# Expert gate and up projections split into two consecutive matmul passes, with their weight loads, semaphores and consumers re-keyed to match

A Trainium2 kernel in raw Bass, reviewed for correctness before it was run.

## The reference

~~~python
import math
import jax, jax.numpy as jnp
from jax import lax
import numpy as np
D_MODEL = 1024
BATCH = 1
SEQ = 256
DEPTH = 2
N_MIXERS = 2
GRID_W = 64
S5_WIDTH = D_MODEL // 2
S5_GROUP = 16
S5_STATE = 64
S5_GROUPS = S5_WIDTH // S5_GROUP
DT_MIN = 1e-3
DT_MAX = 1e-1
N_HEADS = 16
HEAD_DIM = D_MODEL // N_HEADS
WIN_ROWS_MAX = 8
WIN_COLS = 16
Q_COL_BLOCK = 16
COL_BAND = Q_COL_BLOCK + WIN_COLS
N_COL_BLOCKS = GRID_W // Q_COL_BLOCK
N_GROUPS = 4
EXPERTS_PER_GROUP = 8
TOP_K_IN_GROUP = 2
EXPERT_FF = D_MODEL // 4
PLE_DIM = 256
N_S5_LAYERS = (DEPTH + 1) // 2
N_NAT_LAYERS = DEPTH // 2
RMS_EPS = 1e-6
MASK_VALUE = -1e30
kernel_name = "hybrid_s5_natten_hmoe_encoder"
def _rmsnorm(x, g):
    xf = x.astype(jnp.float32)
    y = xf * lax.rsqrt(jnp.mean(xf * xf, axis=-1, keepdims=True) + RMS_EPS)
    return (y * g.astype(jnp.float32)).astype(x.dtype)
def _ssm_combine(left, right):
    a_l, b_l = left
    a_r, b_r = right
    return a_r * a_l, a_r * b_l + b_r
def _s5_mixer(h, w_in, lam_re, lam_im, log_dt, b_re, b_im, c_re, c_im, d_skip, w_out):
    bsz, seq, _ = h.shape
    f32 = jnp.float32
    u = (h @ w_in).astype(f32)
    ug = u.reshape(bsz, seq, S5_GROUPS, S5_GROUP)
    y = d_skip.astype(f32) * u
    for direction, reverse in ((0, False), (1, True)):
        lam = lax.complex(lam_re[direction].astype(f32), lam_im[direction].astype(f32))
        dt = jnp.exp(log_dt[direction].astype(f32))[:, None]
        lam_bar = jnp.exp(lam * dt)
        b = lax.complex(b_re[direction].astype(f32), b_im[direction].astype(f32))
        c = lax.complex(c_re[direction].astype(f32), c_im[direction].astype(f32))
        b_bar = ((lam_bar - 1.0) / lam)[..., None] * b
        bu = jnp.einsum('gph,blgh->blgp', b_bar, ug)
        a = jnp.broadcast_to(lam_bar, bu.shape)
        _, states = lax.associative_scan(_ssm_combine, (a, bu), axis=1, reverse=reverse)
        y = y + jnp.einsum('ghp,blgp->blgh', c, states).real.reshape(bsz, seq, S5_WIDTH)
    act = jax.nn.gelu(y).astype(h.dtype)
    val, gate = jnp.split(act @ w_out, 2, axis=-1)
    return val * jax.nn.sigmoid(gate)
def _nat_mixer(h, w_qkv, q_norm, k_norm, rpb, w_o):
    bsz, seq, _ = h.shape
    rows = seq // GRID_W
    kh = min(WIN_ROWS_MAX, rows)
    qkv = (h @ w_qkv).reshape(bsz, seq, 3, N_HEADS, HEAD_DIM)
    q = _rmsnorm(qkv[:, :, 0], q_norm).astype(jnp.float32)
    k = _rmsnorm(qkv[:, :, 1], k_norm).astype(jnp.float32)
    v = qkv[:, :, 2]
    qg = q.reshape(bsz, rows, GRID_W, N_HEADS, HEAD_DIM)
    kg = k.reshape(bsz, rows, GRID_W, N_HEADS, HEAD_DIM)
    vg = v.reshape(bsz, rows, GRID_W, N_HEADS, HEAD_DIM)
    q_cols = np.arange(N_COL_BLOCKS)[:, None] * Q_COL_BLOCK + np.arange(Q_COL_BLOCK)[None, :]
    band_start = np.clip(np.arange(N_COL_BLOCKS) * Q_COL_BLOCK - WIN_COLS // 2, 0, GRID_W - COL_BAND)
    band_cols = band_start[:, None] + np.arange(COL_BAND)[None, :]
    win_start = np.clip(q_cols - WIN_COLS // 2, 0, GRID_W - WIN_COLS)
    rel_c = band_cols[:, None, :] - q_cols[:, :, None]
    col_mask = jnp.asarray((band_cols[:, None, :] >= win_start[:, :, None])
                           & (band_cols[:, None, :] < win_start[:, :, None] + WIN_COLS))
    col_idx = jnp.asarray(np.clip(rel_c + WIN_COLS - 1, 0, 2 * WIN_COLS - 2))
    band_cols_j = jnp.asarray(band_cols)
    rpb_f = rpb.astype(jnp.float32)
    scale = 1.0 / math.sqrt(HEAD_DIM)
    def row_fn(r):
        rs = jnp.clip(r - kh // 2, 0, rows - kh)
        q_row = lax.dynamic_index_in_dim(qg, r, axis=1, keepdims=False)
        q_blk = q_row.reshape(bsz, N_COL_BLOCKS, Q_COL_BLOCK, N_HEADS, HEAD_DIM)
        k_rows = lax.dynamic_slice_in_dim(kg, rs, kh, axis=1)
        v_rows = lax.dynamic_slice_in_dim(vg, rs, kh, axis=1)
        k_band = k_rows[:, :, band_cols_j]
        v_band = v_rows[:, :, band_cols_j]
        s = jnp.einsum('bjqhd,brjchd->bhjqrc', q_blk, k_band) * scale
        row_idx = rs + jnp.arange(kh) - r + (WIN_ROWS_MAX - 1)
        bias = rpb_f[:, row_idx][:, :, col_idx]
        s = s + jnp.transpose(bias, (0, 2, 3, 1, 4))[None]
        s = jnp.where(col_mask[None, None, :, :, None, :], s, MASK_VALUE)
        prob = jax.nn.softmax(s.reshape(s.shape[:4] + (kh * COL_BAND,)), axis=-1)
        prob = prob.reshape(s.shape).astype(v.dtype)
        o = jnp.einsum('bhjqrc,brjchd->bjqhd', prob, v_band)
        return o.reshape(bsz, GRID_W, N_HEADS, HEAD_DIM)
    out = lax.map(row_fn, jnp.arange(rows))
    out = jnp.moveaxis(out, 0, 1).reshape(bsz, seq, D_MODEL)
    return out @ w_o
def _hier_moe(h, w_group, b_group, w_expert, b_expert, w_gate, w_up, w_down):
    bsz, seq, d = h.shape
    t = h.reshape(bsz * seq, d)
    g_logits = (t @ w_group + b_group).astype(jnp.float32)
    g_prob = jax.nn.softmax(g_logits, axis=-1)
    g_val, g_idx = lax.top_k(g_prob, 1)
    e_logits = (t @ w_expert + b_expert).astype(jnp.float32).reshape(-1, N_GROUPS, EXPERTS_PER_GROUP)
    chosen = jnp.take_along_axis(e_logits, g_idx[:, :, None], axis=1)[:, 0]
    e_prob = jax.nn.softmax(chosen, axis=-1)
    e_val, e_idx = lax.top_k(e_prob, TOP_K_IN_GROUP)
    e_val = e_val / jnp.sum(e_val, axis=-1, keepdims=True)
    within = jnp.sum(jax.nn.one_hot(e_idx, EXPERTS_PER_GROUP, dtype=jnp.float32) * e_val[..., None], axis=1)
    combine = (jax.nn.one_hot(g_idx[:, 0], N_GROUPS, dtype=jnp.float32)[:, :, None]
               * g_val[:, :, None] * within[:, None, :]).astype(h.dtype)
    y = jnp.zeros_like(t)
    for g in range(N_GROUPS):
        a = jnp.einsum('td,edf->tef', t, w_gate[g])
        u = jnp.einsum('td,edf->tef', t, w_up[g])
        act = jax.nn.silu(a) * u * combine[:, g, :, None]
        y = y + jnp.einsum('tef,efd->td', act, w_down[g])
    return y.reshape(bsz, seq, d)
def setup_inputs(seed: int = 0) -> dict:
    key = jax.random.key(seed)
    ks = jax.random.split(key, 32)
    f32 = jnp.float32
    def nrm(k, shape, scale):
        return jax.random.normal(k, shape, f32) * scale
    n_idx = jnp.arange(S5_STATE, dtype=f32)
    s5_shape = (N_S5_LAYERS, 2, S5_GROUPS, S5_STATE)
    inp = {}
    inp["x"] = nrm(ks[0], (BATCH, SEQ, D_MODEL), 1.0)
    inp["p"] = nrm(ks[1], (DEPTH, BATCH, SEQ, PLE_DIM), 1.0)
    inp["norm_mix"] = 1.0 + nrm(ks[2], (DEPTH, D_MODEL), 0.01)
    inp["norm_ffn"] = 1.0 + nrm(ks[3], (DEPTH, D_MODEL), 0.01)
    inp["norm_ple"] = 1.0 + nrm(ks[4], (DEPTH, D_MODEL), 0.01)
    inp["s5_w_in"] = nrm(ks[5], (N_S5_LAYERS, D_MODEL, S5_WIDTH), D_MODEL ** -0.5)
    inp["s5_lam_re"] = -0.5 + nrm(ks[6], s5_shape, 0.01)
    inp["s5_lam_im"] = math.pi * n_idx + nrm(ks[7], s5_shape, 0.01)
    inp["s5_log_dt"] = jax.random.uniform(ks[8], (N_S5_LAYERS, 2, S5_GROUPS), f32,
                                          math.log(DT_MIN), math.log(DT_MAX))
    b_scale = (2.0 * S5_GROUP) ** -0.5
    inp["s5_b_re"] = nrm(ks[9], s5_shape + (S5_GROUP,), b_scale)
    inp["s5_b_im"] = nrm(ks[10], s5_shape + (S5_GROUP,), b_scale)
    c_shape = (N_S5_LAYERS, 2, S5_GROUPS, S5_GROUP, S5_STATE)
    inp["s5_c_re"] = nrm(ks[11], c_shape, 0.5 ** 0.5)
    inp["s5_c_im"] = nrm(ks[12], c_shape, 0.5 ** 0.5)
    inp["s5_d"] = nrm(ks[13], (N_S5_LAYERS, S5_WIDTH), 1.0)
    inp["s5_w_out"] = nrm(ks[14], (N_S5_LAYERS, S5_WIDTH, 2 * D_MODEL), S5_WIDTH ** -0.5)
    inp["nat_w_qkv"] = nrm(ks[15], (N_NAT_LAYERS, D_MODEL, 3 * D_MODEL), D_MODEL ** -0.5)
    inp["nat_q_norm"] = 1.0 + nrm(ks[16], (N_NAT_LAYERS, HEAD_DIM), 0.01)
    inp["nat_k_norm"] = 1.0 + nrm(ks[17], (N_NAT_LAYERS, HEAD_DIM), 0.01)
    inp["nat_rpb"] = nrm(ks[18], (N_NAT_LAYERS, N_HEADS, 2 * WIN_ROWS_MAX - 1, 2 * WIN_COLS - 1), 0.02)
    inp["nat_w_o"] = nrm(ks[19], (N_NAT_LAYERS, D_MODEL, D_MODEL), D_MODEL ** -0.5)
    inp["moe_w_group"] = nrm(ks[20], (DEPTH, D_MODEL, N_GROUPS), D_MODEL ** -0.5)
    inp["moe_b_group"] = nrm(ks[21], (DEPTH, N_GROUPS), 0.01)
    inp["moe_w_expert"] = nrm(ks[22], (DEPTH, D_MODEL, N_GROUPS * EXPERTS_PER_GROUP), D_MODEL ** -0.5)
    inp["moe_b_expert"] = nrm(ks[23], (DEPTH, N_GROUPS * EXPERTS_PER_GROUP), 0.01)
    e_shape = (DEPTH, N_GROUPS, EXPERTS_PER_GROUP)
    inp["moe_w_gate"] = nrm(ks[24], e_shape + (D_MODEL, EXPERT_FF), D_MODEL ** -0.5)
    inp["moe_w_up"] = nrm(ks[25], e_shape + (D_MODEL, EXPERT_FF), D_MODEL ** -0.5)
    inp["moe_w_down"] = nrm(ks[26], e_shape + (EXPERT_FF, D_MODEL), EXPERT_FF ** -0.5)
    inp["ple_w_proj"] = nrm(ks[27], (DEPTH, PLE_DIM, D_MODEL), PLE_DIM ** -0.5)
    inp["ple_w_gate"] = nrm(ks[28], (DEPTH, D_MODEL, D_MODEL), D_MODEL ** -0.5)
    return inp
def reference(x, p, norm_mix, norm_ffn, norm_ple,
              s5_w_in, s5_lam_re, s5_lam_im, s5_log_dt, s5_b_re, s5_b_im,
              s5_c_re, s5_c_im, s5_d, s5_w_out,
              nat_w_qkv, nat_q_norm, nat_k_norm, nat_rpb, nat_w_o,
              moe_w_group, moe_b_group, moe_w_expert, moe_b_expert,
              moe_w_gate, moe_w_up, moe_w_down,
              ple_w_proj, ple_w_gate):
    for i in range(DEPTH):
        j = i // N_MIXERS
        h = _rmsnorm(x, norm_mix[i])
        if i % N_MIXERS == 0:
            x = x + _s5_mixer(h, s5_w_in[j], s5_lam_re[j], s5_lam_im[j], s5_log_dt[j],
                              s5_b_re[j], s5_b_im[j], s5_c_re[j], s5_c_im[j],
                              s5_d[j], s5_w_out[j])
        else:
            x = x + _nat_mixer(h, nat_w_qkv[j], nat_q_norm[j], nat_k_norm[j],
                               nat_rpb[j], nat_w_o[j])
        h = _rmsnorm(x, norm_ffn[i])
        x = x + _hier_moe(h, moe_w_group[i], moe_b_group[i], moe_w_expert[i], moe_b_expert[i],
                          moe_w_gate[i], moe_w_up[i], moe_w_down[i])
        gate = jax.nn.sigmoid(_rmsnorm(x, norm_ple[i]) @ ple_w_gate[i])
        x = x + gate * (p[i] @ ple_w_proj[i])
    return x
_drawn_inputs = setup_inputs
def setup_inputs(seed=0):
    import zlib
    import numpy as np
    out = dict(_drawn_inputs(seed))
    spreads = {}
    factors = {'norm_ple': 8.0,
     's5_lam_re': 7.021,
     'nat_q_norm': 6.581,
     'nat_k_norm': 8.0,
     'nat_rpb': 28.957,
     'moe_b_group': 8.0,
     'moe_b_expert': 3.981}
    for name, (base, spread) in spreads.items():
        noise = np.random.default_rng([zlib.crc32(name.encode()), seed]).standard_normal(out[name].shape)
        drawn = base * np.exp(spread * noise) if base else spread * noise
        out[name] = __import__('jax').numpy.asarray(drawn.astype(out[name].dtype))
    for name, factor in factors.items():
        out[name] = (out[name] * factor).astype(out[name].dtype)
    return out
~~~

## The kernel before

This version passed the check below.

Parts that the change does not touch are left out, as marked.

~~~python
import math
from contextlib import ExitStack
import concourse.bass as bass
from concourse import mybir
F32 = mybir.dt.float32
F32R = mybir.dt.float32r
U32 = mybir.dt.uint32
I32 = mybir.dt.int32
ALU = mybir.AluOpType
ACT = mybir.ActivationFunctionType
AX = mybir.AxisListType
P = 128
D = 1024
T = 256
TT = T // P
KD = D // P
EPS = 1e-6
SG, SH, SP_ = 32, 16, 64
SW = SG * SH
L = 8
NC_ = T // L
NH, HD, GW, ROWS = 16, 64, 64, 4
NPR = NH // 2
QC, BC = 16, 32
NB_ = GW // QC
BAND = (0, 8, 24, 32)
UDC = 63
WR, WC = 8, 16
MASKV = -1e30
NG, EG = 4, 8
NE = NG * EG
FF = 256
CAP = 64
GE = 4
GS = GE * CAP
NQ = NE // GE
NP = NE // 2
MAGIC = 12582912.0
TWO_PI_HI = 6.28125
TWO_PI_LO = 2 * math.pi - 6.28125
TURN = 6.2831850
# ... lines 42 to 45 left out
def program(nc, I, out):
    ctx = ExitStack()
    with ctx:
        sems = {}
        def S(name):
            if name not in sems:
                sems[name] = ctx.enter_context(nc.semaphore(name))
# ... lines 53 to 92 left out
        A_H = A0 + 8192
        hhi = at("hhi", [P, TT, KD, P], F32R, A_H)
        hlo = at("hlo", [P, TT, KD, P], F32R, A_H + 8192)
        A_XG = A_H + 16384
# ... lines 97 to 100 left out
        A_HI = A_XG + 32768
        A_O = A_HI + 32768
# ... lines 103 to 109 left out
        A_S = A_O + 8192
# ... lines 111 to 114 left out
        A_W = A_S + 2048 + 4096
# ... lines 116 to 118 left out
        A_R = A_W + 5632
        RS = 6144
        assert A_R + 4 * RS * 4 <= 229368
        ring = [at(f"ring{s}", [P, RS], F32, A_R + s * RS * 4) for s in range(4)]
        ring += [at(f"ring{4 + s}", [P, RS], F32, A_XG + 16384 + s * RS * 4) for s in range(2)]
        S_OV = 5
        PS = ctx.enter_context(nc.psum_tensor("PS", [P, 8, 512], F32))
        ubias = nc.dram_tensor("ubias", (NH, ROWS * UDC * ROWS), F32, kind="Internal").ap()
        ud = nc.dram_tensor("ud", (SW, T), F32, kind="Internal").ap()
        def kp(w, k):
            return w.rearrange("(p k) n -> p k n", k=k)
        items = []
        def item(s, *parts):
            items.append((s, parts))
            return len(items) - 1
        IT = {}
        IT["w_in"] = item(0, (0, I["s5_w_in"][0].rearrange("(k p) n -> p k n", p=P)))
        wo_s5 = I["s5_w_out"][0].rearrange("(k p) n -> p k n", p=P)
        IT["w_out"] = [item(0, (0, wo_s5[:, :, 0:D])), item(1, (0, wo_s5[:, :, D:2 * D]))]
        moe_item = []
        def moe_items(i, order_):
            moe_item.append(len(items))
            for e in range(NE):
                g, j = divmod(e, EG)
# ... lines 143 to 146 left out
        def by_rows(ap, r):
            return ap.rearrange("(r t c) n -> r c t n", r=ROWS, t=TT)[r]
        def ple_items(i, s0):
            wg = I["ple_w_gate"][i].rearrange("(k p) n -> p k n", p=P)
# ... lines 151 to 153 left out
            c = item((s0 + 2) % 4, (0, wg[:, :, 512:1024]))
            return (a, b, c)
        moe_items(0, (2, 3, 0, 1, 4, 5))
        IT["ple"] = [ple_items(0, 0)]
# ... lines 158 to 161 left out
        moe_items(1, (3, 0, 4, 5, 1, 2))
        IT["ple"].append(ple_items(1, 1))
        prev, nth, last, cnt = [], [], {}, {}
        for n, (s, _) in enumerate(items):
            prev.append(last.get(s))
            last[s] = n
            cnt[s] = cnt.get(s, 0) + 1
            nth.append(cnt[s])
        dense = [IT["ple"][0][0], IT["ple"][0][2]] + IT["qkv"] + [IT["ple"][1][0], IT["ple"][1][2]]
        done = {IT["w_in"]: ("s5_T", 3)}
        done.update({n: ("glu_done", 4) for n in IT["w_out"]})
        for i in range(2):
            done.update({moe_item[i] + e: ("d_done", 2 * (NP * i + e // 2) + 2) for e in range(NE)})
            done.update({n: ("split_done", 4 * dense.index(n if n in dense else IT["ple"][i][0]) + 4)
                         for n in IT["ple"][i]})
        done.update({n: ("split_done", 4 * dense.index(n) + 4) for n in IT["qkv"]})
        done.update({n: ("wo_done", c + 3) for c, n in enumerate(IT["wo"])})
        loaded = [S(f"slot_loaded{s}") for s in range(6)]
        down_loaded = [S(f"down_loaded{s}") for s in range(6)]
        later = [S(f"later_loaded{s}") for s in range(6)]
        nth_moe, cnt_ = {}, {}
        for i in range(2):
            for e in range(NE):
                s_ = items[moe_item[i] + e][0]
                cnt_[s_] = cnt_.get(s_, 0) + 1
                nth_moe[moe_item[i] + e] = cnt_[s_]
        def arrived(eng, n):
            eng.wait_ge(loaded[items[n][0]], 80 * nth[n])
        def later_arrived(eng, n):
            eng.wait_ge(later[items[n][0]], 32 * nth_moe[n])
        IN_HALVES = (3, 4, NP - 1)
        def in_halves(n):
            return (n - moe_item[0 if n < moe_item[1] else 1]) // 2 in IN_HALVES
        def down_arrived(eng, n):
            eng.wait_ge(down_loaded[items[n][0]], 16 * nth_moe[n])
        GBANK = (0, 1, 2, 3, 6, 7, 0, 1)
        SEEN = NE + 2
        def blocks(i, e, part):
            return SEEN * i + (2 * part + e + 1 if e < 2 else e + 3)
        V_BANK = (0, 5, 0, 2)
        block = ctx.enter_context(nc.Block())
        GD = (2, 3, 4)
        NI = {0: 0, 2: 1, 3: 2, 5: 3}
        x_part = (S("glu_used"), S("wo_used"))
        O1 = A_R + RS * 4
        A_T = A_R + 2 * RS * 4
        s5W = at("s5W", [P, 2, SG, L, SH], F32, A_XG)
        s5V = at("s5V", [P, 2, SG, L, SH], F32, A_HI)
        s5WT = at("s5WT", [P, SG, 2, P], F32, A_T)
        tmp = [at(f"tmp{n}", [P, SG // 2, L, SH], F32, A_T + 32768 + 8192 * n) for n in range(2)]
        s5T = [at("s5T0", [P, SG, P], F32, A_T + 32768), at("s5T1", [P, SG, P], F32, A_T)]
# ... lines 213 to 246 left out
        RX = A_W
# ... lines 248 to 285 left out
        V_OF = ((vt, 0), (vb, 0), (vb, 1), (vt, 1))
# ... lines 287 to 310 left out
        oo = at("oo", [CAP, D], F32, A_H + 1024)
        slu = at("slu", [CAP, FF], F32, A_H + 5120)
        wso = at("wso", [CAP, 1], F32, A_H + 6144)
        acto = at("acto", [CAP, FF], F32, A_H + 6176)
        actTo = at("actTo", [P, 2, CAP], F32, A_H + 7200)
        oe = at("oe", [P, 1], F32, A_H + 8320)
# ... lines 317 to 321 left out
        NOV = (T // CAP - 1) * NE
# ... lines 323 to 331 left out
        SB = (0, 1, 6)
        def load_router(eng, i):
# ... lines 334 to 336 left out
            eng.dma_start(rbias[:, 0:NE], bc(I["moe_b_expert"][i], 0, P)).then_inc(S("router_loaded"), 16)
        def seq(eng, sem):
            n = [0]
            def link(ins):
                n[0] += 1
                ins.then_inc(sem, 1)
                eng.wait_ge(sem, n[0])
            return link
        NB = 4
        def store(eng, n, rows):
            c, t = divmod(n, 2)
            cs = slice(512 * c, 512 * c + 512)
            eng.wait_ge(S("ple_used"), 4 + n + 1)
            for r in rows:
                eng.dma_start(by_rows(out[0], r)[:, t, cs], x[r::ROWS, t, cs]).then_inc(S("stored"), 16)
        @block.sync
        def _(sp):
            def load(n):
                s, parts = items[n]
                if prev[n] is not None:
                    name, value = done[prev[n]]
                    sp.wait_ge(S(name), value)
                for j, (c, src, *rows) in enumerate(parts):
                    w = 1
                    for m in src.shape[1:]:
                        w *= m
                    dst = ring[s][:, c:c + w] if not rows else ring[s][rows[0]::ROWS, c:c + w]
                    if len(src.shape) == 3:
                        dst = dst.rearrange("p (k n) -> p k n", k=src.shape[1])
                    sp.dma_start(dst, src).then_inc(loaded[s], 80 - 16 * (len(parts) - 1) if j == 0 else 16)
            def load_gate_up(n):
                s, (gate_, up_, down_) = items[n]
                if prev[n] is not None:
                    name, value = done[prev[n]]
                    sp.wait_ge(S(name), value)
                sp.dma_start(ring[s][:, 0:2048], gate_[1]).then_inc(loaded[s], 80)
                sp.dma_start(ring[s][:, 2048:4096], up_[1]).then_inc(later[s], 32)
            def load_pair(n):
                i, e = (0, n - moe_item[0]) if n < moe_item[1] else (1, n - moe_item[1])
                if not in_halves(n):
                    sp.wait_ge(S("gu_done"), NP * i + e // 2 - 2)
                    for m in (n, n + 1):
                        s, (gate_, up_, down_) = items[m]
                        sp.dma_start(ring[s][:, 0:2048], gate_[1]).then_inc(loaded[s], 80)
                        sp.dma_start(ring[s][:, 2048:4096], up_[1]).then_inc(later[s], 32)
                    return
                for half in range(2):
                    sp.wait_ge(S("gu_done" if half else "gu_half"), NP * i + e // 2 - 2)
                    for m in (n, n + 1):
                        s, (gate_, up_, down_) = items[m]
                        cs = slice(1024 * half, 1024 * half + 1024)
                        sem = later[s] if half else loaded[s]
                        sp.dma_start(ring[s][:, 0:2048][:, cs], gate_[1][:, cs]).then_inc(sem, 16 if half else 64)
                        sp.dma_start(ring[s][:, 2048:4096][:, cs], up_[1][:, cs]).then_inc(sem, 16)
            def load_down(n, first):
                s, (gate_, up_, down_) = items[n]
                if not first:
                    name, value = done[prev[n]]
                    sp.wait_ge(S(name), value)
                sp.dma_start(ring[s][:, 4096:6144], down_[1]).then_inc(down_loaded[s], 16)
            sp.dma_start(lam[:, 0], I["s5_lam_re"][0].rearrange("d g p -> g d p")).then_inc(S("lam_loaded"), 16)
            sp.dma_start(lam[:, 1], I["s5_lam_im"][0].rearrange("d g p -> g d p")).then_inc(S("lam_loaded"), 16)
            sp.dma_start(ldt[:, :], I["s5_log_dt"][0].rearrange("d g -> g d"),
                         allow_slow_non_contiguous=True).then_inc(S("lam_loaded"), 16)
            for c, nm in enumerate(("s5_b_re", "s5_b_im")):
                sp.dma_start(braw[64 * c:64 * c + 64, :, :], I[nm][0].rearrange("d g p h -> (d g) p h"))\
                    .then_inc(S("b_loaded"), 16)
            for r in range(ROWS):
                sp.dma_start(x[r::ROWS, :, :], by_rows(I["x"][0], r)).then_inc(S("x_loaded"), 16)
            sp.dma_start(gT[:, 5, :], I["norm_mix"][0].rearrange("(k p) -> p k", p=P),
                         allow_slow_non_contiguous=True).then_inc(S("gain_loaded"), 16)
            load(IT["w_in"])
# ... lines 409 to 433 left out
            for i in range(2):
                m0 = moe_item[i]
                for e in range(6):
                    if items[m0 + e][0] == 4:
                        if i == 0:
                            sp.wait_ge(S("x_ready"), 1)
                        else:
                            sp.wait_ge(S("k_T"), 2 * TT)
                            sp.wait_ge(S("split_done"), 4 * dense.index(IT["qkv"][5]) + 4)
                    if i == 1 and items[m0 + e][0] == 5:
                        sp.wait_ge(S("pv_done"), NPR)
                        load_down(m0 + 1, True)
                    load_gate_up(m0 + e)
                    if i == 0 or e != 1:
                        load_down(m0 + e, True)
                for p in range(3, NP + 1):
# ... lines 450 to 474 left out
            for n in range(4):
                store(sp, n, range(ROWS) if n < 3 else (0, 1))
            sp.wait_ge(S("stored"), 64 * ROWS)
        @block.gpsimd
        def _(pool):
# ... lines 480 to 507 left out
            def norm_pow(n):
                pool.wait_ge(S("ms_ready"), NI[n] + 1)
                m = slice(2 * (NI[n] % 2), 2 * (NI[n] % 2) + TT)
                pool.tensor_tensor(rstd[:, m], ms[:, m], mhalf[:, 0:TT], ALU.pow).then_inc(S("rstd_ready"), 1)
            def moe(i):
# ... lines 513 to 519 left out
                        .then_inc(S("frstd_ready"), 1)
                pool.wait_ge(x_part[i], 4)
                link(pool.iota(iota_si[:, :], pattern=[[1, 2 * T]], base=0, channel_multiplier=0))
                pool.tensor_copy(iota_s[:, :], iota_si[:, :]).then_inc(S("wr_ready"), 1)
                for t in range(TT):
                    pool.wait_ge(S("hhi_ready"), TT * i + t + 1)
                    pool.tensor_tensor(hlo[:, t], hf[:, t], hhi[:, t].bitcast(F32), ALU.subtract)\
                        .then_inc(S("hlo_ready"), 1)
                pool.wait_ge(S("begin_ready"), i + 1)
                for part in range(2):
                    pool.wait_ge(S("xg_ready"), KD * i + 4 * part + 4)
                    for e in range(2):
                        first = pool.value_load(begin_i[0:1, e:e + 1], min_val=0, max_val=2 * T - CAP)
                        pool.tensor_copy(xe[:, e, 4 * part:4 * part + 4, :],
                                         xg[:, 4 * part:4 * part + 4, bass.ds(first, CAP)]).then_inc(S("xe_ready"), 1)
                pool.wait_ge(S("row_done"), 2 * i + 2)
                for e in range(2, NE):
                    if e >= 4:
                        pool.wait_ge(S("gu_done"), NP * i + (e - 4) // 2 + 1)
                    first = pool.value_load(begin_i[0:1, e:e + 1], min_val=0, max_val=2 * T - CAP)
                    pool.tensor_copy(xe[:, e % 4, :, :], xg[:, :, bass.ds(first, CAP)]).then_inc(S("xe_ready"), 1)
            pool.wait_ge(S("angle_steps"), 3)
            t8, t8n = t32[:, 0], t32[:, 1]
            ct0, ct1 = sc[5][:, :, :], ctab[:, :, :]
            link(pool.tensor_scalar(t8, pq[:, 2], float(L), None, ALU.mult))
            link(pool.tensor_scalar(t8n, t8, MAGIC, None, ALU.add))
            link(pool.tensor_scalar(t8n, t8n, MAGIC, None, ALU.subtract))
            link(pool.tensor_tensor(t8, t8, t8n, ALU.subtract))
            link(pool.tensor_tensor(ct0, bc(t8, 2, NC_), bc(cidx[:, :], 1, SG), ALU.mult))
            link(pool.tensor_scalar(ct1, ct0, MAGIC, None, ALU.add))
            norm_pow(0)
            link(pool.tensor_scalar(ct1, ct1, MAGIC, None, ALU.subtract))
            pool.tensor_tensor(ct0, ct0, ct1, ALU.subtract).then_inc(S("cphase_ready"), 1)
            for n in range(8):
                q, c = divmod(n % 4, 2)
                g0 = slice(16 * q, 16 * q + 16)
                dst = (s5W if n < 4 else s5V)[:, c, g0]
                minus = c == (0 if n < 4 else 1)
                pool.wait_ge(S("prod_ready"), n + 1)
                pool.tensor_tensor(dst, dst, tmp[n % 2][:, :, :, :], ALU.subtract if minus else ALU.add)\
                    .then_inc(S("sum_ready"), 1)
            pool.wait_ge(S("sum_ready"), 8)
# ... lines 562 to 617 left out
            for c in range(2):
# ... lines 619 to 621 left out
                for n, (p0, p1, t, src0) in enumerate(((0, 96, 0, 32), (96, P, 1, 0), (0, 32, 0, 96), (32, P, 1, 0))):
                    pool.dma_start(vb[p0:p1, n // 2, cs], vt[src0:src0 + p1 - p0, t, cs]).then_inc(S("v_moved_later" if c else "v_moved"), 16)
            moe(1)
            norm_pow(5)
        @block.scalar
        def _(ac):
# ... lines 628 to 743 left out
                link(ac.activation(hf[:, t], x[:, t, :].rearrange("p (a k) -> p k a", k=KD), ACT.Copy,
                                   scale=frstd[:, t:t + 1]))
                ac.activation(hhi[:, t], hf[:, t], ACT.Copy).then_inc(S("hhi_ready"), 1)
            for n in range(4):
                ac.wait_ge(S("glu_done"), n + 1)
                if n >= 2:
                    ac.wait_ge(S("glu_used"), n - 1)
                ac.activation(glu[n % 2][:, :], PS[:, 5 + 2 * (n % 2), :], ACT.Sigmoid).then_inc(S("sig_ready"), 1)
                if n == 1:
                    square(0, 0)
                elif n == 2:
                    x_evict(0, 0)
                    token_split(0, 0)
            def gather_evict(i, k):
                ac.wait_ge(S("gather_done"), KD * i + k + 1)
                ac.activation(xg[:, k, :], PS[:, GBANK[k], :], ACT.Copy, scale=gT[:, i, k:k + 1])\
                    .then_inc(S("xg_ready"), 1)
            def silu(i, p):
                ac.wait_ge(S("gu_done"), NP * i + p + 1)
                if p >= 2:
                    ac.wait_ge(S("act_T"), NP * i + p - 1)
                ac.activation(act[:, p % 2], PS[:, 0, 0:FF].rearrange("p (f k) -> p k f", k=2), ACT.Silu)\
                    .then_inc(S("silu_ready"), 1)
            def out_hi(i, p):
                for n in range(2):
                    ac.wait_ge(S("d_done"), 2 * (NP * i + p) + n + 1)
                    if n == 0 and NP * i + p:
                        ac.wait_ge(S("comb_done"), NP * i + p)
                    ac.activation(ohi[:, 512 * n:512 * n + 512], PS[:, 2 + n, :], ACT.Copy)\
                        .then_inc(S("ohi_ready"), 1)
            def moe(i):
                square(i, 1)
                x_evict(i, 1)
                token_split(i, 1)
                ac.wait_ge(S("top_ready"), i + 1)
                for t in range(TT):
                    ac.activation(gex[:, t, :], lg[:, t, NE:NE + NG], ACT.Exp, bias=ngm[:, t:t + 1],
# ... lines 781 to 793 left out
            def moe_more(i):
                def more(n):
                    name = lambda what: S(f"ov_{what}{i}")
                    ac.wait_ge(name("tensor"), n * 3 + 1)
                    ac.activation(slu[:, :], PS[0:CAP, 2, 0:FF], ACT.Silu).then_inc(name("silu"), 1)
                overflow(ac, i, more, last=lambda: ac.wait_ge(S(f"ov_vector{i}"), 14 * NOV))
            def ple(i):
# ... lines 801 to 809 left out
                def sigmoid(n):
                    k = 4 * i + n
                    if n == 2:
                        ac.wait_ge(S("first_done"), i + 1)
                    else:
                        ac.wait_ge(S("split_done"), 4 * dense.index(gb if n == 3 else ga) + 4)
                    if k >= 2:
                        ac.wait_ge(S("ple_used"), k - 1)
# ... lines 818 to 881 left out
        def _(ve):
# ... lines 883 to 991 left out
            C_, S_ = ctab[:, :, :], stab[:, :, :]
# ... lines 993 to 1002 left out
            N = SG * NC_
# ... lines 1004 to 1100 left out
            def bounds_of(i):
# ... lines 1102 to 1106 left out
                link(ve.tensor_copy(tal[:, :, :], tally))
                for h_ in range(2):
                    b = slice(CAP * h_, CAP * h_ + CAP)
                    link(ve.tensor_copy(bounds[b, :, :], tal[b, :, h_::2]))
                link(ts(col[:, :], bounds[:, 1, :], float(2 * T - CAP), row64[:, 0:1], ALU.min, ALU.add))
                link(tt(okr[:, 0, :], bounds[:, 0, :], bounds[:, 1, :], ALU.add))
# ... lines 1113 to 1134 left out
            def weights_of(i, p):
                link(stt(wjunk[:, :], srow[:, :], col[:, p:p + 1], wrow[:, :], ALU.is_equal, ALU.mult,
                         accum_out=wcol[:, p:p + 1]))
            def slots_of(i, p):
                n = NP * i + p
                if p >= 2:
                    ve.wait_ge(S("comb_done"), n - 1)
                link(ts(selT[:, p % 2, :], srow[:, 0:T], col[:, p:p + 1], None, ALU.is_equal))
                stt(selT[:, p % 2, :], srow[:, T:2 * T], col[:, p:p + 1], selT[:, p % 2, :].bitcast(F32), ALU.is_equal,
                    ALU.add).then_inc(S("selT_ready"), 1)
            def actT_evict(i, p):
                ve.wait_ge(S("act_T"), NP * i + p + 1)
                if NP * i + p:
                    ve.wait_ge(S("d_done"), 2 * (NP * i + p))
                ve.tensor_copy(actT[:, :, :].rearrange("p k s -> p (k s)"), PS[:, 1, 0:2 * P])\
                    .then_inc(S("actT_ready"), 1)
            def gate(i, p):
                ve.wait_ge(S("silu_ready"), NP * i + p + 1)
                stt(act[:, p % 2], act[:, p % 2], wcol[:, p:p + 1],
                    PS[:, 0, FF:2 * FF].rearrange("p (f k) -> p k f", k=2), ALU.mult, ALU.mult)\
                    .then_inc(S("act_ready"), 1)
            def out_lo(i, p):
                for n in range(2):
                    ve.wait_ge(S("ohi_ready"), 2 * (NP * i + p) + n + 1)
                    cs = slice(512 * n, 512 * n + 512)
                    tt(olo[:, cs], PS[:, 2 + n, :], ohi[:, cs].bitcast(F32), ALU.subtract)\
                        .then_inc(S("olo_ready"), 1)
            def moe(i):
                mean_square(i, 1)
                x_evict(i, 1)
                route(i)
                bounds_of(i)
                rows(i)
                rows_evict(i)
                weights_of(i, 0)
                for p in range(NP):
                    if p:
# ... lines 1172 to 1186 left out
                def more(n):
# ... lines 1188 to 1217 left out
                    ve.wait_ge(name("silu"), n + 1)
                    stt(acto[:, :], slu[:, :], wso[:, 0:1], PS[0:CAP, 2, FF:2 * FF], ALU.mult, ALU.mult)\
                        .then_inc(name("vector"), 1)
                    ve.wait_ge(name("tensor"), n * 3 + 2)
# ... lines 1222 to 1334 left out
        def _(pe):
# ... lines 1336 to 1494 left out
            for s in range(L):
                for j in range(4):
                    r = slice(NC_ * j, NC_ * j + NC_)
                    ins = mm(PS[:, j, NC_ * s:NC_ * s + NC_], ys[r, s].rearrange("c g h -> c (g h)"), ident[r, r],
                             start=True, stop=True)
            ins.then_inc(S("s5_T"), 1)
# ... lines 1501 to 1508 left out
            for n in range(4):
# ... lines 1510 to 1512 left out
                for w in range(2):
                    wv = ring[w][:, 0:4 * D].rearrange("p (k n) -> p k n", k=4)
                    for k in range(4):
                        if (n, w) == (0, 0):
                            pe.wait_ge(S("gelu_ready"), k + 1)
                        ins = mm(PS[:, 4 + 2 * (n % 2) + w, :], yT[4][:, k, P * t:P * t + P],
                                 wv[:, k, 512 * c:512 * c + 512], start=k == 0, stop=k == 3)
                ins.then_inc(S("glu_done"), 1)
                if n == 2:
                    x_T(0, 0)
            def router(i, t):
# ... lines 1524 to 1528 left out
                for k in range(KD):
                    ins = mm(PS[:, 4 + t, 0:NE + NG], hT[:, k, P * t:P * t + P], wr[:, k, :],
                             start=k == 0, stop=k == KD - 1)
                ins.then_inc(S("logits_done"), 1)
            def places(i):
                pe.wait_ge(S("msk_ready"), i + 1)
                dst = PS[:, 4, 0:TT * NE].rearrange("p (t e) -> p t e", t=TT)
                for t in range(TT):
                    mm(dst, ones[:, :], bc(mb[:, t, 1], 1, TT), start=t == 0, stop=False)
                mm(dst[:, 1], ones[:, :], mb[:, 0, 0], start=False, stop=False)
                mm(dst, tri[:, :], msk, start=False, stop=True).then_inc(S("pos_done"), 1)
                for t in range(TT):
                    ins = mm(PS[:, 5, 64:64 + 2 * NE], ones[:, :], mb[:, t].rearrange("p w e -> p (w e)"),
                             start=t == 0, stop=t == 1)
                ins.then_inc(S("tally_done"), 1)
            def constant(n):
                for _ in range(n):
                    mm(PS[:, 6, :].rearrange("p (b n) -> p b n", b=4), ones[:, :], bc(ones[:, :], 1, 4),
                       start=True, stop=True)
            def gather(i, k):
                if k >= 6:
                    pe.wait_ge(S("xg_ready"), KD * i + k - 5)
                for w, half in enumerate((hhi, hlo)):
                    for t in range(TT):
                        ins = mm(PS[:, GBANK[k], :], half[:, t, k, :], sel[:, t, :], start=(w, t) == (0, 0),
                                 stop=(w, t) == (1, 1))
                ins.then_inc(S("gather_done"), 1)
            def spread_rows(i):
                for n in range(2):
                    pe.wait_ge(S("xg_ready"), KD * i + n + 3)
                    pe.wait_ge(S("diag_ready"), 2 * TT * i + TT * n + TT)
                    mm(PS[:, 2 + n, :], ones[:, :].bitcast(F32), diag[:, n].rearrange("p j t s -> p (j t s)"), start=True, stop=True)\
                        .then_inc(S("row_done"), 1)
            def gate_up(i, p, k0, k1):
                n = NP * i + p
                wv = []
                for h_ in range(2):
                    it = moe_item[i] + 2 * p + h_
                    if k0 == 0:
                        arrived(pe, it)
                    if k0 or not in_halves(it):
                        later_arrived(pe, it)
                    wv.append(ring[items[it][0]][:, 0:4096].rearrange("p (u k f) -> p k u f", u=2, k=KD))
                pe.wait_ge(S("xe_ready"), blocks(i, 2 * p + 1, k0 // 4))
                if k0 == 0:
                    if p:
                        pe.wait_ge(S("act_ready"), n)
                    else:
                        pe.wait_ge(S("xg_ready"), KD * i + 7)
                for k in range(k0, k1):
                    for h_ in range(2):
                        ins = mm(PS[CAP * h_:CAP * h_ + CAP, 0, :].rearrange("p (u f) -> p u f", u=2),
                                 xe[:, (2 * p + h_) % 4, k, :], wv[h_][:, k], start=k == 0, stop=k == KD - 1)
                ins.then_inc(S("gu_done" if k1 == KD else "gu_half"), 1)
            def act_transposes(i, p):
                pe.wait_ge(S("act_ready"), NP * i + p + 1)
                if p:
                    pe.wait_ge(S("actT_ready"), NP * i + p)
                else:
                    pe.wait_ge(S("xg_ready"), KD * i + KD)
                for k in range(2):
                    ins = pe.transpose(PS[:, 1, P * k:P * k + P], act[:, p % 2, k, :], ident[:, :])
                ins.then_inc(S("act_T"), 1)
            def down(i, p, n):
                wd = []
                for h_ in range(2):
                    it = moe_item[i] + 2 * p + h_
                    if n == 0:
                        down_arrived(pe, it)
                    wd.append(ring[items[it][0]][:, 4096:6144].rearrange("p (k n) -> p k n", k=2))
                if n == 0:
                    pe.wait_ge(S("actT_ready"), NP * i + p + 1)
                    if p:
                        pe.wait_ge(S("olo_ready"), 2 * (NP * i + p))
                    else:
                        pe.wait_ge(S("row_ready"), 2 * i + 2)
                for k in range(2):
                    for h_ in range(2):
                        ins = mm(PS[CAP * h_:CAP * h_ + CAP, 2 + n, :], actT[:, k, CAP * h_:CAP * h_ + CAP],
                                 wd[h_][:, k, 512 * n:512 * n + 512], start=k == 0, stop=k == 1)
                ins.then_inc(S("d_done"), 1)
            def combine(i, p):
                pe.wait_ge(S("selT_ready"), NP * i + p + 1)
                for n in range(2):
                    pe.wait_ge(S("olo_ready"), 2 * (NP * i + p) + n + 1)
                    for t in range(TT):
                        for w, o_half in enumerate((ohi, olo)):
                            ins = mm(PS[:, 4 + 2 * n + t, :], selT[:, p % 2, P * t:P * t + P],
                                     o_half[:, 512 * n:512 * n + 512], start=(p, w) == (0, 0),
                                     stop=(p, w) == (NP - 1, 1))
                ins.then_inc(S("comb_done"), 1)
            def moe(i):
                router(i, 0)
                x_T(i, 1)
                constant(2)
                router(i, 1)
                constant(24)
                places(i)
                constant(5)
                pe.wait_ge(S("hhi_ready"), TT * (i + 1))
                pe.wait_ge(S("hlo_ready"), TT * (i + 1))
                pe.wait_ge(S("sel_ready"), TT * (i + 1))
                pe.wait_ge(x_part[i], 4)
                for k in range(KD):
                    gather(i, k)
                for p in range(NP):
                    gate_up(i, p, 0, 4)
                    if p == 0:
                        spread_rows(i)
                    gate_up(i, p, 4, KD)
                    if p:
                        act_transposes(i, p - 1)
                    if p >= 2:
                        combine(i, p - 2)
                    if p:
                        down(i, p - 1, 0)
                        down(i, p - 1, 1)
                act_transposes(i, NP - 1)
                combine(i, NP - 2)
                down(i, NP - 1, 0)
                down(i, NP - 1, 1)
                pj = IT["ple"][i][1]
                arrived(pe, pj)
                pv = ring[items[pj][0]][:, 2048:2560].rearrange("p (t n) -> p t n", t=TT)
                for k in range(2):
                    for t in range(TT):
                        ins = pe.transpose(PS[:, 0, T * k + P * t:T * k + P * t + P], pv[:, t, k::2], ident[:, :])
                ins.then_inc(S("p_T"), 1)
                combine(i, NP - 1)
                def more(n):
# ... lines 1659 to 1661 left out
                    pe.wait_ge(name("vector"), n * 14 + 10)
                    wv = ring[s][:, 0:4096].rearrange("p (u k f) -> p u k f", u=2, k=KD)
                    for u in range(2):
                        for k in range(KD):
                            ins = mm(PS[0:CAP, 2, FF * u:FF * u + FF], xo[:, k, :], wv[:, u, k, :],
                                     start=k == 0, stop=k == KD - 1)
                    ins.then_inc(name("tensor"), 1)
                    pe.wait_ge(name("vector"), n * 14 + 11)
                    for k in range(2):
                        ins = mm(PS[:, 3, CAP * k:CAP * k + CAP], acto[:, k::2], ident[0:CAP, 0:CAP],
                                 start=True, stop=True)
                    ins.then_inc(name("tensor"), 1)
                    pe.wait_ge(name("vector"), n * 14 + 12)
                    wd = ring[s][:, 4096:6144].rearrange("p (k n) -> p k n", k=2)
                    for c in range(2):
                        for k in range(2):
                            ins = mm(PS[0:CAP, c, :], actTo[:, k, :], wd[:, k, 512 * c:512 * c + 512],
                                     start=k == 0, stop=k == 1)
                    ins.then_inc(name("free"), 1)
                    pe.wait_ge(name("vector"), n * 14 + 13)
                    for t in range(TT):
                        for c in range(2):
                            ins = mm(PS[:, 4 + 2 * c + t, :], selTo[:, P * t:P * t + P], oo[:, 512 * c:512 * c + 512],
                                     start=True, stop=True)
                    ins.then_inc(name("tensor"), 1)
                overflow(pe, i, more, last=lambda: pe.wait_ge(S(f"ov_vector{i}"), 14 * NOV))
            def ple(i):
                ga, pj, gb = IT["ple"][i]
                sp_ = items[pj][0]
                wp_v = ring[sp_][:, 0:2048].rearrange("p (k n) -> p k n", k=2)
                def projection(n):
                    c, t = divmod(n, 2)
                    for k in range(2):
                        mm(PS[:, n, :], pT[:, k, P * t:P * t + P], wp_v[:, k, 512 * c:512 * c + 512],
                           start=k == 0, stop=k == 1)
                d = 2 * i
# ... lines 1698 to 1715 left out
            def qk_T(t):
                pe.wait_ge(S("qkn_ready"), t + 1)
                for b, what in ((4, "q_T"), (6, "k_T")):
                    for n in range(2):
                        if t:
                            pe.wait_ge(S("qT_ready") if b == 4 else S("kT_ready"), n + 1)
                        for a in range(4):
                            hd = (0 if b == 4 else NH) + 2 * (4 * n + a)
# ... lines 1724 to 1760 left out
            def values(a):
                if a % 4 == 0:
                    pe.wait_ge(S("v_moved_later" if a else "v_moved"), 64)
                pe.wait_ge(S("probT_ready"), a + 1)
                if a >= 2:
# ... lines 1766 to 1795 left out
_INS = ["x", "p", "norm_mix", "norm_ffn", "norm_ple", "s5_w_in", "s5_lam_re", "s5_lam_im", "s5_log_dt",
# ... lines 1797 to 1799 left out
def kernel(**inputs):
# ... lines 1801 to 1805 left out
    for name in _INS:
        a = np.ascontiguousarray(inputs[name])
        arrays[f"in_{name}"] = a
        views[name] = nc.dram_tensor(f"in_{name}", a.shape, mybir.dt.from_np(a.dtype), kind="ExternalInput").ap()
    out = nc.dram_tensor("out_0", (1, T, D), F32, kind="ExternalOutput").ap()
# ... lines 1811 to 1814 left out
~~~

## The change

The change replaces the contraction-half split of each expert pair's gate/up matmul with a split by matrix. All eight k steps of the gate projection run first and signal `gate_done`; all eight of the up projection follow and signal `up_done`. ScalarE can then start SiLU as soon as the gate half is complete, while TensorE is still on the up half. The sync queue can refill the gate half of a weight slot one pass earlier, and the special `in_halves` pairs disappear.

~~~diff
--- before.py
+++ after.py
@@ -188,11 +188,8 @@
         def arrived(eng, n):
             eng.wait_ge(loaded[items[n][0]], 80 * nth[n])
         def later_arrived(eng, n):
             eng.wait_ge(later[items[n][0]], 32 * nth_moe[n])
-        IN_HALVES = (3, 4, NP - 1)
-        def in_halves(n):
-            return (n - moe_item[0 if n < moe_item[1] else 1]) // 2 in IN_HALVES
         def down_arrived(eng, n):
             eng.wait_ge(down_loaded[items[n][0]], 16 * nth_moe[n])
         GBANK = (0, 1, 2, 3, 6, 7, 0, 1)
         SEEN = NE + 2
@@ -372,23 +369,14 @@
                 sp.dma_start(ring[s][:, 0:2048], gate_[1]).then_inc(loaded[s], 80)
                 sp.dma_start(ring[s][:, 2048:4096], up_[1]).then_inc(later[s], 32)
             def load_pair(n):
                 i, e = (0, n - moe_item[0]) if n < moe_item[1] else (1, n - moe_item[1])
-                if not in_halves(n):
-                    sp.wait_ge(S("gu_done"), NP * i + e // 2 - 2)
+                for u in range(2):
+                    sp.wait_ge(S("up_done" if u else "gate_done"), NP * i + e // 2 - 2)
                     for m in (n, n + 1):
-                        s, (gate_, up_, down_) = items[m]
-                        sp.dma_start(ring[s][:, 0:2048], gate_[1]).then_inc(loaded[s], 80)
-                        sp.dma_start(ring[s][:, 2048:4096], up_[1]).then_inc(later[s], 32)
-                    return
-                for half in range(2):
-                    sp.wait_ge(S("gu_done" if half else "gu_half"), NP * i + e // 2 - 2)
-                    for m in (n, n + 1):
-                        s, (gate_, up_, down_) = items[m]
-                        cs = slice(1024 * half, 1024 * half + 1024)
-                        sem = later[s] if half else loaded[s]
-                        sp.dma_start(ring[s][:, 0:2048][:, cs], gate_[1][:, cs]).then_inc(sem, 16 if half else 64)
-                        sp.dma_start(ring[s][:, 2048:4096][:, cs], up_[1][:, cs]).then_inc(sem, 16)
+                        s, parts = items[m]
+                        sp.dma_start(ring[s][:, 2048 * u:2048 * u + 2048], parts[u][1])\
+                            .then_inc(later[s] if u else loaded[s], 32 if u else 80)
             def load_down(n, first):
                 s, (gate_, up_, down_) = items[n]
                 if not first:
                     name, value = done[prev[n]]
@@ -534,9 +522,9 @@
                                          xg[:, 4 * part:4 * part + 4, bass.ds(first, CAP)]).then_inc(S("xe_ready"), 1)
                 pool.wait_ge(S("row_done"), 2 * i + 2)
                 for e in range(2, NE):
                     if e >= 4:
-                        pool.wait_ge(S("gu_done"), NP * i + (e - 4) // 2 + 1)
+                        pool.wait_ge(S("up_done"), NP * i + (e - 4) // 2 + 1)
                     first = pool.value_load(begin_i[0:1, e:e + 1], min_val=0, max_val=2 * T - CAP)
                     pool.tensor_copy(xe[:, e % 4, :, :], xg[:, :, bass.ds(first, CAP)]).then_inc(S("xe_ready"), 1)
             pool.wait_ge(S("angle_steps"), 3)
             t8, t8n = t32[:, 0], t32[:, 1]
@@ -758,9 +746,9 @@
                 ac.wait_ge(S("gather_done"), KD * i + k + 1)
                 ac.activation(xg[:, k, :], PS[:, GBANK[k], :], ACT.Copy, scale=gT[:, i, k:k + 1])\
                     .then_inc(S("xg_ready"), 1)
             def silu(i, p):
-                ac.wait_ge(S("gu_done"), NP * i + p + 1)
+                ac.wait_ge(S("gate_done"), NP * i + p + 1)
                 if p >= 2:
                     ac.wait_ge(S("act_T"), NP * i + p - 1)
                 ac.activation(act[:, p % 2], PS[:, 0, 0:FF].rearrange("p (f k) -> p k f", k=2), ACT.Silu)\
                     .then_inc(S("silu_ready"), 1)
@@ -1149,8 +1137,9 @@
                 ve.tensor_copy(actT[:, :, :].rearrange("p k s -> p (k s)"), PS[:, 1, 0:2 * P])\
                     .then_inc(S("actT_ready"), 1)
             def gate(i, p):
                 ve.wait_ge(S("silu_ready"), NP * i + p + 1)
+                ve.wait_ge(S("up_done"), NP * i + p + 1)
                 stt(act[:, p % 2], act[:, p % 2], wcol[:, p:p + 1],
                     PS[:, 0, FF:2 * FF].rearrange("p (f k) -> p k f", k=2), ALU.mult, ALU.mult)\
                     .then_inc(S("act_ready"), 1)
             def out_lo(i, p):
@@ -1558,29 +1547,31 @@
                     pe.wait_ge(S("xg_ready"), KD * i + n + 3)
                     pe.wait_ge(S("diag_ready"), 2 * TT * i + TT * n + TT)
                     mm(PS[:, 2 + n, :], ones[:, :].bitcast(F32), diag[:, n].rearrange("p j t s -> p (j t s)"), start=True, stop=True)\
                         .then_inc(S("row_done"), 1)
-            def gate_up(i, p, k0, k1):
+            def gate_up(i, p, u):
                 n = NP * i + p
                 wv = []
                 for h_ in range(2):
                     it = moe_item[i] + 2 * p + h_
-                    if k0 == 0:
+                    if u == 0:
                         arrived(pe, it)
-                    if k0 or not in_halves(it):
+                    else:
                         later_arrived(pe, it)
-                    wv.append(ring[items[it][0]][:, 0:4096].rearrange("p (u k f) -> p k u f", u=2, k=KD))
-                pe.wait_ge(S("xe_ready"), blocks(i, 2 * p + 1, k0 // 4))
-                if k0 == 0:
+                    wv.append(ring[items[it][0]][:, 2048 * u:2048 * u + 2048].rearrange("p (k f) -> p k f", k=KD))
+                if u == 0:
+                    pe.wait_ge(S("xe_ready"), blocks(i, 2 * p + 1, 0))
                     if p:
                         pe.wait_ge(S("act_ready"), n)
                     else:
                         pe.wait_ge(S("xg_ready"), KD * i + 7)
-                for k in range(k0, k1):
+                for k in range(KD):
+                    if (p, u, k) == (0, 0, KD // 2):
+                        pe.wait_ge(S("xe_ready"), blocks(i, 1, 1))
                     for h_ in range(2):
-                        ins = mm(PS[CAP * h_:CAP * h_ + CAP, 0, :].rearrange("p (u f) -> p u f", u=2),
+                        ins = mm(PS[CAP * h_:CAP * h_ + CAP, 0, FF * u:FF * u + FF],
                                  xe[:, (2 * p + h_) % 4, k, :], wv[h_][:, k], start=k == 0, stop=k == KD - 1)
-                ins.then_inc(S("gu_done" if k1 == KD else "gu_half"), 1)
+                ins.then_inc(S("up_done" if u else "gate_done"), 1)
             def act_transposes(i, p):
                 pe.wait_ge(S("act_ready"), NP * i + p + 1)
                 if p:
                     pe.wait_ge(S("actT_ready"), NP * i + p)
@@ -1631,12 +1622,12 @@
                 pe.wait_ge(x_part[i], 4)
                 for k in range(KD):
                     gather(i, k)
                 for p in range(NP):
-                    gate_up(i, p, 0, 4)
+                    gate_up(i, p, 0)
                     if p == 0:
                         spread_rows(i)
-                    gate_up(i, p, 4, KD)
+                    gate_up(i, p, 1)
                     if p:
                         act_transposes(i, p - 1)
                     if p >= 2:
                         combine(i, p - 2)
~~~

## The check

The check is the build for the chip, then a run in the instruction-level simulator with its race detector on. The run must end, and the outputs must be finite and agree with the reference within bounds. The ways it can end:

A. it passes
B. a data race: two accesses to the same memory (SBUF, PSUM or DRAM) that nothing orders, a PSUM bank conflict among them
C. a semaphore race: a wait that different increments can meet, or an increment or clear that is not ordered with a wait and can change what the wait sees
D. deadlock or hang: instructions wait on each other for ever, whether the build finds the cycle, the simulator stops, or the run times out
E. NaN or inf turns up in an output or on the way
F. wrong values: finite, but they differ from the reference by more than the check allows
G. a read of memory that was never written or still holds another tile's data, or an access out of bounds
H. the build refuses the kernel: no space, an operand or instruction that the hardware rules do not allow, or a check of the builder such as low-precision accumulation
I. the chip stops the program with an error

## The review, before the run

**PSUM bank 0, the new overlap.** `gate_up(i, p, u)` writes `PS[CAP * h_:CAP * h_ + CAP, 0, FF * u:FF * u + FF]`. Gate takes columns 0–255 of bank 0 and up takes columns 256–511 of the same bank. Each is 256 fp32, so together they fill one 2 KiB bank on all 128 partitions.

`silu` now waits for `gate_done >= NP*i+p+1`, not for the up pass, then reads `PS[:, 0, 0:FF]`. After incrementing `gate_done`, TensorE goes straight on to `gate_up(i, p, 1)`. Its waits there are `later_arrived` for the up weights, which do not involve ScalarE. Only trip p = 0 has `spread_rows` in between, and that does not wait for SiLU either.

So for each of the 32 (i, p) trips, 16 TensorE writes into bank 0 are unordered with a ScalarE read of bank 0, on the same four quadrants. The columns are disjoint, but that does not help. The Trainium skill's PSUM page says two engines on one bank and quadrant collide even at disjoint columns, and that the guard must be by bank × quadrant. The first up matmul also has `start=True`, which clears written bits over the whole bank on the quadrants it writes.

The old code had no such overlap. SiLU waited for `gu_done`, after the last write of both halves, and the next pair's writes waited for `act_ready`. Elsewhere the kernel keeps concurrent stages in different banks: `down` fills bank 3 while `out_hi` reads bank 2, and `act_transposes` uses bank 1.

**Bank 0, other orders.**
- `gate` on VectorE waits for `silu_ready` and the added `up_done`, so its read of columns 256–511 follows every up write and the SiLU read. Safe.
- The next pair's gate pass waits for `act_ready >= n`, which follows both reads. Safe.
- For p = 0, `xg_ready >= KD*i+7` covers gather block 6, which used bank 0. Safe.
- The accumulation is numerically sound. The gate group has stopped before up's `start=True`, and that clears bits, not data.

**Weight slots.**
- Pair p reuses the slots of pair p−3. The gate refill waits for `gate_done >= NP*i+p-2`, which is pair p−3's gate pass; the up refill waits for `up_done` at the same count. Each half is overwritten only after its reads.
- Counts: `loaded` gains 80 per item against `80 * nth`; `later` gains 32 against `32 * nth_moe`. Both match on every path, including `load_gate_up`.
- For the expert loads, only one transfer per slot is in flight on each semaphore. No semaphore race found.

**`xe`.** Pair 0 needs counts 2 and then 4. The second wait sits at `(p, u, k) == (0, 0, KD // 2)`. Pair 1 needs 6, which is 4 + 2. GpSimd overwrites block e−4 only after `up_done >= NP*i+(e-4)//2+1`, the last reader. Safe.

**Deadlock.**
- Pair 0's gate pass now waits for all of `xg` before `spread_rows`. All eight gathers are already issued, and GpSimd makes both parts of blocks 0 and 1 before its `row_done` wait. No cycle is visible.
- `silu` at p waits for the transposes of p−2, which precede it in TensorE order.
- A leftover `gu_done` in an omitted region would hang, but every visible use was renamed.

**Layout.** `"p (k f) -> p k f"` on `2048 * u` matches the old `(u k f)` order, and the destination is 256 columns wide. Column tiles at partitions 0 and 64 are unchanged, and `act` reuse is still guarded by `act_T`.

**Least trusted place:** `silu` waiting on `gate_done` while the up pass writes the same bank. The escape would be a race detector that compares PSUM by byte rather than by bank.

Chances: A 9%, B 83%, C 1%, D 3%, E 0.5%, F 1%, G 1%, H 1%, I 0.5%.

Forecast: B

## The result

The version failed with a data race.

~~~text
PsumBankConflict: PSUM bank conflict (core 0): Activation READ(PS) and the earlier PE WRITE(PS) both use PSUM bank 0, partitions 0-31, and nothing orders them: the earlier instruction is PE instruction #715 and engine Activation is only synchronized with PE instructions through #706. Two engines may not access one 2048-byte PSUM bank within the same 32-partition quadrant at the same time, reads included and whether or not their bytes overlap (here partitions 0-63 on PE and 0-127 on Activation): the bank is one single-ported RAM per partition and the hardware does not arbitrate. On trn2 the NEFF runs to completion and NRT reports TRAINIUM_NC_ERROR_TYPE_PSUM_COLLISION (NRT_EXEC_COMPLETED_WITH_ERR, code 1004), a colliding read can return corrupted data and a colliding Activation or DVE write is mostly dropped; measured for every pairing of a PE write, an Activation read or write and a DVE read or write in one block, clean across quadrants and across banks. Order the two with a semaphore wait, or put them on different banks. (neuron-cc's scheduler fences such pairs, in a pass concourse does not run; Tile serializes the accesses to each PSUM bank.)
Prior Instruction I-5163 :  PE Matmult out=[dt.float32@PS_set+256:[[4096, 64], [1, 256]]] in=[dt.float32@ring2_96_set+2816:[[6144, 128], [1, 256]], dt.float32@xe_82_set+192:[[2048, 128], [1, 64]]] start_tensor_calc=False stop_tensor_calc=False tile_size=(128, 64) tile_position=(0, 0) 
Current Instruction I-2161 : ACT Activation wait:S[gate_done]>=1 out=[dt.float32@act_91_set:[[512, 128], [1, 256]]] in=[dt.float32@PS_set:[[4096, 128], [1, 2], [2, 128]], 0, 1, 0] func=ActivationFunctionType.Silu  update:S[silu_ready]++1
~~~

## The repair

A later version passed the same check. Against the failing version:

~~~diff
--- before.py
+++ after.py
@@ -741,19 +741,19 @@
                     square(0, 0)
                 elif n == 2:
                     x_evict(0, 0)
                     token_split(0, 0)
             def gather_evict(i, k):
                 ac.wait_ge(S("gather_done"), KD * i + k + 1)
                 ac.activation(xg[:, k, :], PS[:, GBANK[k], :], ACT.Copy, scale=gT[:, i, k:k + 1])\
                     .then_inc(S("xg_ready"), 1)
             def silu(i, p):
-                ac.wait_ge(S("gate_done"), NP * i + p + 1)
+                ac.wait_ge(S("up_done"), NP * i + p + 1)
                 if p >= 2:
                     ac.wait_ge(S("act_T"), NP * i + p - 1)
                 ac.activation(act[:, p % 2], PS[:, 0, 0:FF].rearrange("p (f k) -> p k f", k=2), ACT.Silu)\
                     .then_inc(S("silu_ready"), 1)
             def out_hi(i, p):
                 for n in range(2):
                     ac.wait_ge(S("d_done"), 2 * (NP * i + p) + n + 1)
                     if n == 0 and NP * i + p:
                         ac.wait_ge(S("comb_done"), NP * i + p)
@@ -1132,19 +1132,18 @@
                     ALU.add).then_inc(S("selT_ready"), 1)
             def actT_evict(i, p):
                 ve.wait_ge(S("act_T"), NP * i + p + 1)
                 if NP * i + p:
                     ve.wait_ge(S("d_done"), 2 * (NP * i + p))
                 ve.tensor_copy(actT[:, :, :].rearrange("p k s -> p (k s)"), PS[:, 1, 0:2 * P])\
                     .then_inc(S("actT_ready"), 1)
             def gate(i, p):
                 ve.wait_ge(S("silu_ready"), NP * i + p + 1)
-                ve.wait_ge(S("up_done"), NP * i + p + 1)
                 stt(act[:, p % 2], act[:, p % 2], wcol[:, p:p + 1],
                     PS[:, 0, FF:2 * FF].rearrange("p (f k) -> p k f", k=2), ALU.mult, ALU.mult)\
                     .then_inc(S("act_ready"), 1)
             def out_lo(i, p):
                 for n in range(2):
                     ve.wait_ge(S("ohi_ready"), 2 * (NP * i + p) + n + 1)
                     cs = slice(512 * n, 512 * n + 512)
                     tt(olo[:, cs], PS[:, 2 + n, :], ohi[:, cs].bitcast(F32), ALU.subtract)\
                         .then_inc(S("olo_ready"), 1)
~~~

## Which parts matter

Each of these was run through the same check:

- only the part of the repair at lines 750 to 750 (from `ac.wait_ge(S("gate_done"), NP * i + p + 1)`) of the failing version: passed the check
- only the part of the repair at lines 1141 to 1141 (from `ve.wait_ge(S("up_done"), NP * i + p + 1)`) of the failing version: failed with a data race, as before

## Why

**The fault.** Gate and up share PSUM bank 0. `gate_up(i, p, u)` writes `PS[CAP * h_:CAP * h_ + CAP, 0, FF * u:FF * u + FF]`, so gate fills columns 0–255 and up fills columns 256–511 of one 2 KiB bank. The change let ScalarE start between the two passes: `ac.wait_ge(S("gate_done"), NP * i + p + 1)` in `silu`, followed by a read of `PS[:, 0, 0:FF]`.

Nothing makes TensorE wait for the SiLU read after it signals `gate_done`. Its next pass, `gate_up(i, p, 1)`, waits for the up weights through `later_arrived`, and not for ScalarE. The SiLU read and the up writes are therefore unordered in the same bank and the same quadrants.

The version before computed gate and up in the same matmuls and signalled `gu_done` after the pair's last one. SiLU waited for that, and the next pair's first write waited for `act_ready`.

**Reading the message.**
- The Activation is `Silu` with `wait:S[gate_done]>=1`. The value `NP * i + p + 1` is 1 only for i = 0, p = 0.
- The matmul writes `PS_set+256` over 64 partitions, which is u = 1 and h_ = 0.
- Its weights start at 2816 = 2048 + 3 · 256 and its `xe` operand at 192 = 3 · 64, so k = 3. `start_tensor_calc=False stop_tensor_calc=False` agrees.
- The numbers fit too. Take #706 as the last gate matmul, which carries the `gate_done` increment, and count one instruction per `mm` call with waits uncounted. The two `spread_rows` matmuls are then #707 and #708, k = 0 to 2 of the up pass are #709 to #714, and k = 3 with h_ = 0 is #715. The `mm` helper is not printed, so this count is a consistency check and not a proof.

The two accesses share no bytes. The message says that bytes do not matter, because the bank is one single-ported RAM per partition.

**The repair.** The line that cures it is the one in `silu`, now `ac.wait_ge(S("up_done"), NP * i + p + 1)`. `up_done` is attached to the last up matmul, so every write of the pair to bank 0 is complete before ScalarE reads. The next pair's writes still wait for `act_ready`, which follows both readers. Run alone, this line passed. It is a real ordering and does not merely quiet the checker.

Removing `ve.wait_ge(S("up_done"), NP * i + p + 1)` from `gate` plays no part in the cure. With the repaired `silu`, `silu_ready` already implies `up_done`, so that wait had become redundant. Run alone, the removal failed with a data race as before. In that state the waits in `gate` would also no longer have ordered VectorE's read of the up columns after the up pass. Which pair of accesses was reported in that run is not shown.

The repair gives up the overlap of SiLU with the up pass. The other gain stays in the code: `load_pair` still waits for `gate_done` before refilling the gate half of a slot.

**Not settled.** The message reports one conflict, so the runs do not show how many of the 32 pairs would have collided. Giving gate and up separate banks would be another cure (not run), but banks 1 to 7 all have other uses in this loop.

## On a chip

Yes, it would do harm wherever the SiLU read and the up matmuls overlap in time. By the Trainium skill's PSUM page, a TensorE write against a ScalarE read in one bank and quadrant raises `PSUM_COLLISION` (status 1004) even at disjoint columns, and colliding reads mostly return wrong data, so the activations could be corrupted. This rests on that page and on the tool message; this kernel was not run on a chip.

## The review in hindsight

The review was right in both letter and cause. The deciding step was to place the two halves in real columns, "Gate takes columns 0–255 of bank 0 and up takes columns 256–511 of the same bank", and then to ask what TensorE waits for after `gate_done`. It found only `later_arrived`, and it checked that `spread_rows` on trip p = 0 does not wait for SiLU either.

It did not let the disjoint columns close the question, but applied the rule by bank and quadrant. It named `silu` waiting on `gate_done` as the least trusted place, which is the line whose change alone made the version pass. The one escape it left open, a detector that compares PSUM by byte, is ruled out by the message's words "whether or not their bytes overlap".

It also saw that the `up_done` wait in `gate` was sound where it stood, and the partial run agrees that this line was not the fault. No real flaw is visible.

## What to carry to other kernels

When a change signals a consumer earlier, after part of a PSUM result, check which bank the producer writes next. If it is the same bank and quadrant, disjoint columns are no protection: the Trainium skill's PSUM page asks for ordering by bank × quadrant, reads included. Unless the parts lie in different banks or quadrants, check that the consumer's access is ordered against every producer write there: the repair makes the consumer wait for the pair's last write, and the next pair's writes wait for the consumers.
